# A change to a kernel

A Trainium2 kernel in Tile. Each change is traced through the code before it is run; then its result is given, and at the end why.

## The inputs

From the reference program:

~~~python
D_MODEL = 1024
BATCH = 1
SEQ = 128
DEPTH = 1
DEC_BATCH = 1
DEC_SEQ = 2048
PAST_LEN = 128
GRID_W = 64
EPS = 1e-6
A_WIDTH = D_MODEL // 2
A_HEADS = 4
A_DV = A_WIDTH // A_HEADS
A_KWIDTH = A_WIDTH // 2
A_DK = A_KWIDTH // A_HEADS
A_RANK = 16
A_TAU = 16.0
A_CHUNK = 64
B_WIDTH = D_MODEL // 4
B_KSIZE = 31
C_WIDTH = D_MODEL // 4
C_HEADS = 4
C_HEAD_DIM = C_WIDTH // C_HEADS
C_CHUNK = 128
MIX_WIDTH = A_WIDTH + B_WIDTH + C_WIDTH
D_FF = 4 * D_MODEL
N_MOD = 6
IN_SPLITS = (
    A_KWIDTH,
    2 * A_KWIDTH,
    2 * A_KWIDTH + A_WIDTH,
    2 * A_KWIDTH + 2 * A_WIDTH,
    2 * A_KWIDTH + 2 * A_WIDTH + 2 * A_RANK,
    2 * A_KWIDTH + 2 * A_WIDTH + 2 * A_RANK + 2 * B_WIDTH,
)
IN_WIDTH = 2 * A_KWIDTH + 2 * A_WIDTH + 2 * A_RANK + 2 * B_WIDTH + 2 * C_WIDTH
kernel_name = "hybrid_gla_conformer_gmlp_diffusion_step"
_drawn_inputs = setup_inputs
def setup_inputs(seed: int = 0) -> dict:
    key = jax.random.key(seed)
    ks = jax.random.split(key, 32)
    f32 = jnp.float32
    L = DEPTH
    def nrm(k, shape, scale):
        return jax.random.normal(k, shape, f32) * scale
    return {
        "x_prompt": nrm(ks[0], (BATCH, SEQ, D_MODEL), 1.0),
        "x_sample": nrm(ks[1], (DEC_BATCH, DEC_SEQ, D_MODEL), 1.0),
        "c": nrm(ks[2], (DEC_BATCH, D_MODEL), 1.0),
        "state_gla": nrm(ks[3], (DEC_BATCH, DEPTH, 2, A_HEADS, A_DK, A_DV), 1.0),
        "c_ctx": nrm(ks[4], (D_MODEL,), 1.0),
        "w_mod": nrm(ks[5], (L, D_MODEL, N_MOD * D_MODEL), 0.5 * D_MODEL ** -0.5),
        "b_mod": nrm(ks[6], (L, N_MOD * D_MODEL), 0.05),
        "norm1_g": 1.0 + nrm(ks[7], (L, D_MODEL), 0.05),
        "w_in": nrm(ks[8], (L, D_MODEL, IN_WIDTH), D_MODEL ** -0.5),
        "w_a_gate": nrm(ks[9], (L, 2, A_RANK, A_KWIDTH), A_RANK ** -0.5),
        "b_a_gate": nrm(ks[10], (L, 2, A_KWIDTH), 0.5),
        "a_norm_g": 1.0 + nrm(ks[11], (L, A_DV), 0.05),
        "w_dw": nrm(ks[12], (L, B_KSIZE, 1, B_WIDTH), B_KSIZE ** -0.5),
        "b_ln_g": 1.0 + nrm(ks[13], (L, B_WIDTH), 0.05),
        "b_ln_b": nrm(ks[14], (L, B_WIDTH), 0.05),
        "c_ln_g": 1.0 + nrm(ks[15], (L, C_WIDTH), 0.05),
        "c_ln_b": nrm(ks[16], (L, C_WIDTH), 0.05),
        "w_s": nrm(ks[17], (L, C_HEADS, C_CHUNK, C_CHUNK), C_CHUNK ** -0.5),
        "b_s": 1.0 + nrm(ks[18], (L, C_HEADS, C_CHUNK), 0.1),
        "w_out": nrm(ks[19], (L, MIX_WIDTH, D_MODEL), MIX_WIDTH ** -0.5),
        "norm2_g": 1.0 + nrm(ks[20], (L, D_MODEL), 0.05),
        "w_ff1": nrm(ks[21], (L, D_MODEL, D_FF), D_MODEL ** -0.5),
        "w_ff2": nrm(ks[22], (L, D_FF, D_MODEL), D_FF ** -0.5),
        "final_g": 1.0 + nrm(ks[23], (D_MODEL,), 0.05),
    }
def setup_inputs(seed=0):
    import zlib
    import numpy as np
    out = dict(_drawn_inputs(seed))
    spreads = {}
    factors = {'state_gla': 8.0,
     'a_norm_g': 6.779,
     'b_ln_g': 8.0,
     'b_ln_b': 8.0,
     'c_ln_g': 8.0,
     'c_ln_b': 8.0,
     'b_s': 5.139,
     'norm2_g': 4.658}
    for name, (base, spread) in spreads.items():
        noise = np.random.default_rng([zlib.crc32(name.encode()), seed]).standard_normal(out[name].shape)
        drawn = base * np.exp(spread * noise) if base else spread * noise
        out[name] = __import__('jax').numpy.asarray(drawn.astype(out[name].dtype))
    for name, factor in factors.items():
        out[name] = (out[name] * factor).astype(out[name].dtype)
    return out
~~~

## The kernel

This version passes the check below. Parts that the changes do not touch are left out, as marked.

~~~python
from contextlib import ExitStack
import concourse.bass as bass
import concourse.tile as tile
from concourse import mybir
from concourse.masks import make_identity
from concourse._compat import with_exitstack
F32 = mybir.dt.float32
F32R = mybir.dt.float32r
U32 = mybir.dt.uint32
AF = mybir.ActivationFunctionType
ALU = mybir.AluOpType
AX = mybir.AxisListType
PSUM = bass.MemoryType.PSUM
DRAM = bass.MemoryType.DRAM
P = 128
D = 1024
KD = D // P
NT = 17
NTOK = NT * P
H = 4
# ... lines 21 to 26 left out
DFF = 4096
# ... lines 28 to 37 left out
def tile_hybrid(
# ... lines 39 to 42 left out
    w_s, b_s, w_out, norm2_g, w_ff1, w_ff2, final_g,
    y_prompt, y_sample, new_state,
):
    nc = tc.nc
    V, S, G, T = nc.vector, nc.scalar, nc.gpsimd, nc.tensor
    ld = nc.sync
    st = nc.gpsimd
    def x_rows(t):
        return x_prompt[0] if t == 0 else x_sample[0, (t - 1) * P:t * P, :]
    def y_rows(t):
        return y_prompt[0] if t == 0 else y_sample[0, (t - 1) * P:t * P, :]
    def act(out, in_, func, scale=1.0, bias=0.0, **kw):
        return S.activation(out=out, in_=in_, func=func, scale=scale, bias=bias, **kw)
    def stt(out, in0, scalar, in1, op0, op1):
        return V.scalar_tensor_tensor(out=out, in0=in0, scalar=scalar, in1=in1, op0=op0, op1=op1)
    dram = ctx.enter_context(tc.tile_pool(name="dram", bufs=1, space=DRAM))
    hT_d = [dram.tile([P, 2, D], F32R, name=f"hT_d{t}") for t in range(NT)]
    qd_d = [dram.tile([P, 512], F32, name=f"qd_d{t}") for t in range(NT)]
    oi_d = [dram.tile([P, 512], F32, name=f"oi_d{t}") for t in range(NT)]
    ss_d = [dram.tile([P, 512], F32, name=f"ss_d{n}") for n in range(2 * NT)]
    mix_d = [dram.tile([P, KD, P], F32, name=f"mix_d{t}") for t in range(NT)]
    x1_d = [dram.tile([P, D], F32, name=f"x1_d{t}") for t in range(NT)]
    gate_d = dram.tile([2, 2, KD, P], F32, name="gate_d")
# ... lines 66 to 72 stand in the diff
    dec = const.tile([P, NT, H, 2], F32, name="dec")
    mhalf = const.tile([P, H], F32, name="mhalf")
    V.memset(mhalf, -0.5)
    modc = const.tile([P, 32, 2], F32, name="modc")
    cols = const.tile([P, NCOL], F32, name="cols")
    bm, blg, blb, clg, g2, ang = (cols[:, a:b] for a, b in ((0, 48), (56, 58), (58, 60), (60, 62), (62, 70), (70, 71)))
    rawp = ctx.enter_context(tc.tile_pool(name="rawp", bufs=1))
    psp = ctx.enter_context(tc.tile_pool(name="psp", bufs=4, space=PSUM))
    xps = ctx.enter_context(ExitStack())
    xpp = xps.enter_context(tc.tile_pool(name="xpp", bufs=1))
    wps = ctx.enter_context(ExitStack())
    wp = wps.enter_context(tc.tile_pool(name="wp", bufs=1))
    hbs = ctx.enter_context(ExitStack())
    hb = hbs.enter_context(tc.tile_pool(name="hb", bufs=2, side="right"))
    def raw():
        return rawp.tile([P, D], F32, tag="raw", name="raw", bufs=3)
    def xp_tile():
        return xpp.tile([P, 1536], F32, tag="xp", name="xp", bufs=3)
    def cacc():
        return rawp.tile([P, D], F32, tag="cacc", name="cacc", bufs=2)
    def wtile(dt=F32R):
        return wp.tile([P, D], dt, tag="w", name="w", bufs=23)
    def hunit():
        return hb.tile([P, 2, D], F32R, name="hb"), hb.tile([P, D], F32, name="hc")
    def zbank():
        return psp.tile([P, 512], F32, tag="z", name="z", bufs=4)
    def gbank():
        return psp.tile([P, 512], F32, tag="g", name="g", bufs=4)
    def mm(out, lhsT, rhs, start=True, stop=True, read=False):
        tc.keep_in_program_order(T.matmul(out, lhsT, rhs, start=start, stop=stop, skip_group_check=read))
    def tr(out, in_, idn=None):
        tc.keep_in_program_order(T.transpose(out, in_, ident if idn is None else idn))
    def ld_in_order(out, in_):
        tc.keep_in_program_order(ld.dma_start(out=out, in_=in_))
    def mm_units(cols, lhs, rhs, done, bank=zbank):
        box = []
        def unit(k):
            if k == 0:
                box.append(bank())
            lh, ll = lhs(k)
            rh, rl = rhs(k)
            mm3(box[0][:, 0:cols], lh, ll, rh, rl, k == 0, k == KD - 1)
            if k == KD - 1:
                done(box[0])
        return [lambda k=k: unit(k) for k in range(KD)]
    def weave(units, items):
        items = sorted(items, key=lambda it: it[0])
        for i, u in enumerate(units):
            while items and items[0][0] <= i:
                items.pop(0)[1]()
            u()
        for _, f in items:
            f()
    def rstd_of(out, ss, n, eps=EPS):
        V.tensor_scalar(out, ss, 1.0 / n, eps, op0=ALU.mult, op1=ALU.add)
        G.tensor_tensor(out=out, in0=out, in1=mhalf[:, 0:out.shape[-1]], op=ALU.pow)
    def gelu2(out, ps, tmp):
        act(tmp, ps, AF.Square)
        stt(tmp, tmp, GELU_A, ps, ALU.add, ALU.mult)
        act(tmp, tmp, AF.Tanh, scale=GELU_S)
        stt(out, tmp, 1.0, ps, ALU.add, ALU.mult)
    def split(hi, lo, src, order=lambda inst: None):
        order(S.copy(out=hi, in_=src))
        order(V.tensor_tensor(out=lo, in0=src, in1=hi.bitcast(F32), op=ALU.subtract))
    def mm3(ps, lh, ll, rh, rl, first, last, read=False):
        mm(ps, lh, rh, first, False, read)
        mm(ps, lh, rl, False, False, read)
        mm(ps, ll, rh, False, last, read)
    def load_pair(w, k0, c0, hi, lo):
        rw = raw()
        ld.dma_start(out=rw.rearrange("p (k n) -> p k n", k=2),
                     in_=w[0, k0 * P:(k0 + 2) * P, c0:c0 + 512].rearrange("(k p) n -> p k n", p=P))
        split(hi, lo, rw)
    def pairs(w, c0, last=None):
        out = []
        def step(kp):
            hi = wtile()
            lo = last() if last is not None and kp == KD // 2 - 1 else wtile()
            load_pair(w, 2 * kp, c0, hi, lo)
            out.append((hi, lo))
        return out, [lambda kp=kp: step(kp) for kp in range(KD // 2)]
    def of_pairs(prs):
        def rhs(k):
            cs_ = slice(k % 2 * 512, (k % 2 + 1) * 512)
            return prs[k // 2][0][:, cs_], prs[k // 2][1][:, cs_]
        return rhs
    def of_unit(hu, a=0):
        def lhs(k):
            ks = slice(k * P, (k + 1) * P)
            return hu[:, a, ks], hu[:, a + 1, ks]
        return lhs
    with ExitStack() as p1:
        cp = p1.enter_context(tc.tile_pool(name="cp1", bufs=1))
        sb = p1.enter_context(tc.tile_pool(name="sb1", bufs=2))
        cs = cp.tile([16, P], F32, name="cs")
        ld_in_order(out=cs[0:8], in_=c_ctx.rearrange("(k p) -> k p", p=P))
        ld_in_order(out=cs[8:16], in_=c[0].rearrange("(k p) -> k p", p=P))
        sg0 = cp.tile([16, P], F32, name="sg0")
        first = S.activation(out=sg0, in_=cs, func=AF.Tanh, scale=0.5)
        with tc.issue_after(first.ins):
            S.preload_act_table_set("natural_log_exp_and_others")
        V.tensor_scalar(sg0, sg0, 0.5, 0.5, op0=ALU.mult, op1=ALU.add)
        V.tensor_tensor(out=sg0, in0=sg0, in1=cs, op=ALU.mult)
        pc = gbank()
# ... lines 177 to 179 left out
        V.tensor_copy(out=sc[:, :, 0:2], in_=pc[:, 0:16].rearrange("p (c k) -> p k c", c=2))
        def prep_load(t, buf, tmp):
            xn = buf()[:, 0:D]
            (ld_in_order if t < 3 else ld.dma_start)(out=xn, in_=x_rows(t))
            ssq = sb.tile([P, 1], F32, name="ssq", bufs=4)
            act(tmp()[:, 0:D], xn, AF.Square, accum_out=ssq)
            rstd_of(ssq, ssq, D)
            V.tensor_scalar(xn, xn, ssq, None, op0=ALU.mult)
# ... lines 188 to 190 left out
        def prep_half(xn, hu, cd, half):
            pt = gbank()
            hu, hf = hu
            for kk in range(4):
                k = half * 4 + kk
                tr(pt[:, kk * P:(kk + 1) * P], xn[:, k * P:(k + 1) * P])
            for kk in range(4):
                k = half * 4 + kk
                o_, i_ = hf[:, k * P:(k + 1) * P], pt[:, kk * P:(kk + 1) * P]
                act(o_, i_, AF.Identity, scale=s1[:, k, cd:cd + 1], bias=sh1[:, k, cd:cd + 1])
            ks = slice(half * 512, (half + 1) * 512)
            split(hu[:, 0, ks], hu[:, 1, ks], hf[:, ks])
        def prep_start(q):
            pt = gbank()
# ... lines 205 to 209 left out
            def finish(t):
                hu, hf = hus[t]
                for kk in range(2):
                    k = 2 * q + kk
                    o_, i_ = hf[:, k * P:(k + 1) * P], pt[:, (2 * t + kk) * P:(2 * t + kk + 1) * P]
                    if kk:
                        r = V.tensor_scalar(o_, i_, s1[:, k, t:t + 1], sh1[:, k, t:t + 1], op0=ALU.mult, op1=ALU.add)
                    else:
                        r = act(o_, i_, AF.Identity, scale=s1[:, k, t:t + 1], bias=sh1[:, k, t:t + 1])
                    tc.keep_in_program_order(r)
                ks = slice(q * 256, (q + 1) * 256)
                split(hu[:, 0, ks], hu[:, 1, ks], hf[:, ks], tc.keep_in_program_order)
                if q % 2:
                    ks = slice(q // 2 * 512, (q // 2 + 1) * 512)
                    st.dma_start(out=hT_d[t][:, :, ks], in_=hu[:, :, ks])
            return finish
        def prep(t, xn):
            hu = hunit()
            def half(kh):
                prep_half(xn, hu, 0 if t == 0 else 1, kh)
                if kh == 1 and t < NT - 2:
                    st.dma_start(out=hT_d[t], in_=hu[0])
            return hu, [lambda: half(0), lambda: half(1)]
# ... lines 233 to 236 left out
        def load_w1(k):
            rw = xp_tile()
            ld_in_order(out=rw[:, 0:768], in_=w_in[0, k * P:(k + 1) * P, 0:768])
            ld_in_order(out=rw[:, 784:1040], in_=w_in[0, k * P:(k + 1) * P, 768:1024])
            for i, o in ((0, 768), (1, 1040)):
                G.tensor_copy(out=rw[:, o:o + 16], in_=rlr[:, k, i * 16:(i + 1) * 16])
            if k % 2 == 0:
                qkw.append((wtile(), wtile()))
            for i in range(4 * k, 4 * k + 4):
                if i % 3 == 0:
                    vw.append(wtile())
            def halves():
                for i in range(2):
                    split(v_piece(4 * k + 2 * i), v_piece(4 * k + 2 * i + 1), rw[:, 512 + i * 272:784 + i * 272],
                          tc.keep_in_program_order)
                qs = slice(k % 2 * 512, (k % 2 + 1) * 512)
                split(qkw[k // 2][0][:, qs], qkw[k // 2][1][:, qs], rw[:, 0:512], tc.keep_in_program_order)
# ... lines 254 to 261 left out
        def mod1(q):
# ... lines 263 to 271 left out
            def step(ks=range(KD)):
# ... lines 273 to 378 left out
        def gla1(t, banks=[zbank] * 3):
# ... lines 380 to 391 left out
            def qk_done(pz):
                qk = w["qk"] = sb.tile([P, 2, H, 2, DK], F32, name="qk", bufs=1)
                for a in (1, 0):
                    src = pz[:, a * 256:(a + 1) * 256].rearrange("p (h k) -> p h k", h=H).unsqueeze(2) \
# ... lines 396 to 400 left out
            units = (mm_units(272, lhs, v_rhs(0), v_done(0), banks[0]) + mm_units(272, lhs, v_rhs(1), v_done(1), banks[1])
# ... lines 402 to 469 left out
            def increments():
                pd = w["pd"] = [gbank() for _ in range(2)]
                for h in range(H):
                    hs = slice(h * P, (h + 1) * P)
# ... lines 474 to 478 left out
            def state(cc):
# ... lines 480 to 483 left out
                for h in range(H):
                    hs = slice(h * P, (h + 1) * P)
# ... lines 486 to 492 left out
                if n == 1:
                    for h in range(H):
                        hs = slice(h * P, (h + 1) * P)
# ... lines 496 to 522 left out
        units, early, late = gla1(0)
# ... lines 524 to 545 left out
        ld_in_order(out=rlr, in_=w_in[0, :, C_LR:C_LR + 32].rearrange("(k p) n -> p k n", p=P))
# ... lines 547 to 568 left out
        for t in range(1, NT):
            items = late
            if t == 1:
                units = units1[2 * KD:]
                items = list(zip((0, 3, 4.5), early + late[:1]))
                early = list(zip((1, 4), early1))
                late = (list(zip((1, 3, 5, 7, 10), late[1:])) + list(zip((5, 8, 15, 12, 17, 17), late1)))
            else:
                units, early, late = gla1(t)
                early = list(zip((16.5, 20), early))
            if t + 1 < NT:
                hus[t + 1], steps = prep(t + 1, xns[t + 1])
                items = items + list(zip((4, 6) if t == 1 else (3, 10.5), steps))
            if t + 2 < NT:
                xns[t + 2] = prep_load(t + 2, xp_tile, xp_tile)
            items = items + early
# ... lines 585 to 602 left out
        banks = []
        lhs = of_unit(hus[NT - 1][0])
        units = mm_units(512, lhs, of_pairs(gw), banks.append) + mm_units(512, lhs, of_pairs(uvw), banks.append)
# ... lines 606 to 608 left out
    for half in range(2):
# ... lines 610 to 616 left out
    def tunit(dt=F32R):
        return tp[0].tile([P, D], dt, tag="T", name="T", bufs=18)
    def gate_row(dst, g, cd):
        ld.dma_start(out=dst, in_=gate_d[g, cd:cd + 1].rearrange("o k p -> o (k p)").broadcast_to([P, D]))
# ... lines 621 to 629 left out
        ld_in_order(out=mt, in_=mix_d[t].rearrange("p k t -> p (k t)"))
        x1 = wtile(F32)
        ld_in_order(out=x1, in_=x_rows(t))
# ... lines 633 to 639 left out
    def out_proj(t):
# ... lines 641 to 645 left out
        tmp = raw() if t == 0 else wtile(F32) if t == NT - 1 else tunit(F32)
        def done(half):
            def f(pz):
                fs = slice(half * 512, (half + 1) * 512)
                V.tensor_tensor(out=tmp[:, fs], in0=pz, in1=g1rows[cd][:, fs], op=ALU.mult)
                V.tensor_tensor(out=x1[:, fs], in0=tmp[:, fs], in1=x1[:, fs], op=ALU.add)
                if half == 1:
                    st.dma_start(out=x1_d[t], in_=x1)
                    ssq = const.tile([P, 1], F32, name="ssq3", bufs=2)
# ... lines 655 to 661 left out
        units = []
        for half in range(2):
            units += mm_units(512, lhs, of_pairs(wo[half]), done(half))
        hs = []
# ... lines 666 to 691 left out
        V.tensor_tensor(out=cb[0][:, 1], in0=b12, in1=b11, op=ALU.subtract)
        V.tensor_tensor(out=cb[0][:, 0], in0=b22, in1=cb[0][:, 1], op=ALU.subtract)
        V.tensor_tensor(out=cb[1][:, 0], in0=b22, in1=b12, op=ALU.subtract)
        V.tensor_tensor(out=cb[1][:, 1], in0=b21, in1=cb[0][:, 0], op=ALU.subtract)
        st.dma_start(out=dst[:, 5, :, js], in_=b22)
        st.dma_start(out=dst[:, 2:4, :, js], in_=cb[0])
# ... lines 698 to 701 left out
    with ExitStack() as p2:
# ... lines 703 to 705 left out
        ld.dma_start(out=bsr, in_=b_s[0:1])
# ... lines 707 to 721 left out
        def mixing_const():
            pt = gbank()
            for h in range(H):
                o_ = pt[(h % 2) * 64:(h % 2 + 1) * 64, (h // 2) * P:(h // 2 + 1) * P]
# ... lines 726 to 736 left out
        class Conv:
# ... lines 738 to 746 left out
            def put(self, t, src):
                r = self.tiles.index(t) * P // self.rw
                n = P // self.rw
                for ct in range(2):
                    S.copy(out=self.xp[:, ct, r:r + n, PAD:PAD + self.rw],
                           in_=src[:, ct * P:(ct + 1) * P].rearrange("p (r w) -> p r w", r=n))
            def steps(self):
                nt = len(self.tiles) * P
                def tap(ct, w):
                    if ct == 0 and w == 0:
                        self.acc = cacc().rearrange("p (c n) -> p c n", c=2)
                    o_ = self.acc[:, ct, 0:nt].rearrange("p (r w) -> p r w", r=self.nr)
# ... lines 759 to 764 left out
                def norm(j):
                    js = slice(j * P, (j + 1) * P)
                    pc = gbank()
                    for ct in range(2):
                        tr(pc[:, ct * P:(ct + 1) * P], self.acc[:, ct, js])
                    tmp = raw()
                    yb = tmp[:, 0:256]
                    normalize(yb, pc[:, 0:256], EPS)
                    self.tmp[j] = tmp
                def silu(j):
                    t = self.tiles[j]
                    tmp = self.tmp[j]
# ... lines 777 to 791 left out
        class ConvQueue:
            def __init__(self):
                self.groups, self.due, self.slot, self.credit = [], [], 0, 0.0
            def add(self, conv):
                taps, norms = conv.steps()
                self.groups.append((conv.tiles, taps, norms))
            def tick(self, rate):
# ... lines 799 to 802 left out
                while self.groups:
                    tiles, taps, norms = self.groups[0]
# ... lines 805 to 824 left out
        def attn2(t):
# ... lines 826 to 828 left out
            else:
                hu = hunit()
                st.dma_start(out=hu[0], in_=hT_d[t])
            w = {}
            sg = sb2.tile([P, 512], F32, name="sg")
            def g_done(pz):
                act(sg, pz, AF.Tanh, scale=0.5)
                stt(sg, sg, 1.0, pz, ALU.add, ALU.mult)
# ... lines 837 to 840 left out
            def glu_done(pz):
                ag = w["ag"] = sb2.tile([P, 256], F32, name="ag")
                act(ag, pz[:, 256:512], AF.Tanh, scale=0.5)
                stt(ag, ag, 1.0, pz[:, 0:256], ALU.add, ALU.mult)
            qd = hu[1][:, 0:512].rearrange("p (h t) -> p h t", h=H)
            ld.dma_start(out=hu[1][:, 0:512], in_=qd_d[t])
            oi = hu[1][:, 512:1024]
            ld.dma_start(out=oi, in_=oi_d[t])
            rs = {}
            for cc in (1, 0):
                rs[cc] = sb2.tile([P, 512], F32, name="r", bufs=4)
                ld.dma_start(out=rs[cc], in_=ss_d[2 * t + cc])
            def scan(cc):
# ... lines 854 to 856 left out
                if t > 0:
                    if r_next is not None:
                        tn, cn = (n + 1) // 2, (n + 1) % 2
                        f = sb2.tile([P, H, P], F32, name="fs", bufs=1)[64:128]
                        G.tensor_tensor(out=f, in0=r_next[64:128].rearrange("p (h v) -> p h v", h=H),
                                        in1=dec[64:128, tn, :, cn:cn + 1].broadcast_to([64, H, P]), op=ALU.mult)
                        G.tensor_tensor(out=r[64:128].rearrange("p (h v) -> p h v", h=H), in0=f,
                                        in1=r[64:128].rearrange("p (h v) -> p h v", h=H), op=ALU.add)
# ... lines 865 to 868 left out
            def o_norm():
                po = gbank()
                for h in range(H):
                    hs = slice(h * P, (h + 1) * P)
                    for cc in range(2):
                        cs_ = slice(cc * CH, (cc + 1) * CH)
                        mm(po[cs_, hs], qd[:, h, cs_], rs[cc][:, hs])
                V.tensor_tensor(out=oi, in0=oi, in1=po, op=ALU.add)
                osq = sb2.tile([P, 512], F32, name="osq")
                s4 = sb2.tile([P, H], F32, name="s4")
                for h in range(H):
                    hs = slice(h * P, (h + 1) * P)
                    act(osq[:, hs], oi[:, hs], AF.Square, accum_out=s4[:, h:h + 1])
                rstd_of(s4, s4, DV)
                for h in range(H):
                    hs = slice(h * P, (h + 1) * P)
                    S.mul(osq[:, hs], oi[:, hs], s4[:, h:h + 1])
                w["on"] = osq
            def o_gate():
                V.tensor_tensor(out=oi, in0=w["on"], in1=sg, op=ALU.mult)
            def o_t():
                pt = gbank()
# ... lines 891 to 893 left out
                S.mul(oa, pt, ang[:, 0:1])
                st.dma_start(out=mix_d[t][:, 0:4, :], in_=oa.rearrange("p (h t) -> p h t", h=H))
            def gate():
                uv = w["uv"]
                pg = gbank()
                for h in range(H):
                    mm(pg[(h % 2) * 64:(h % 2 + 1) * 64, (h // 2) * P:(h // 2 + 1) * P],
                       uv[:, 256 + h * 64:256 + (h + 1) * 64], wsT[:, h, :])
                pu = gbank()
                for ct in range(2):
                    tr(pu[:, ct * P:(ct + 1) * P], uv[:, ct * P:(ct + 1) * P])
                oc = sb2.tile([P, 2, P], F32, name="oc")
                for ct in range(2):
                    stt(oc[:, ct, :], pg[:, ct * P:(ct + 1) * P], clg[:, ct:ct + 1], tcn[:, ct, :],
                        ALU.mult, ALU.add)
                V.tensor_tensor(out=oc, in0=oc, in1=pu[:, 0:256].rearrange("p (c n) -> p c n", c=2), op=ALU.mult)
                st.dma_start(out=mix_d[t][:, 6:8, :], in_=oc)
            def conv_in():
                nonlocal conv
                if conv is None or t not in conv.tiles:
                    conv = Conv([g for g in cgroups if t in g][0])
                pt = gbank()
                for ct in range(2):
                    tr(pt[:, ct * P:(ct + 1) * P], w["ag"][:, ct * P:(ct + 1) * P])
                conv.put(t, pt)
                if t == conv.tiles[0]:
                    cq.add(conv)
            return hu, [g_done, uv_done, glu_done], [scans, o_norm, o_gate, o_t], [gate, conv_in]
        def ticks(n, rate):
            return [(p_ + 0.5, lambda: cq.tick(rate / n)) for p_ in range(n)]
        stt(s2, modc[:, 2 * KD:3 * KD, :], 1.0, g2.unsqueeze(2).broadcast_to([P, KD, 2]), ALU.add, ALU.mult)
        glw, gl_steps = pairs(w_in, C_GLU, lambda: cp2.tile([P, D], F32R, name="wlast"))
        weights = [gw, uvw, glw]
        late = []
        for t in range(NT - 1, -1, -1):
            hu, done, early, late2 = attn2(t)
            lhs = of_unit(hu[0])
            if t == NT - 1:
                early[0]()
                for f, pz in zip(done, banks):
# ... lines 934 to 938 left out
                late = list(zip((0, 0.5, 1.5, 6.5, 5.0, 7, 13, 8.5), (mixing, tap_columns, early[1], mixing_const, early[2],
                                                            *late2, early[3])))
            else:
                units = sum([mm_units(512, lhs, of_pairs(w_), d_) for w_, d_ in zip(weights, done)], [])
                items = late + list(zip((7, 12.5, 17, 21) if t == NT - 2 else (0, 5.5, 13.5, 29), early)) + ticks(24, RATE2)
                if t == 0:
                    items += zip((8.5, 10.5, 13, 17.5, 17, 18.5, 20, 21.5), wo_steps)
                weave(units, items)
                late = list(zip((8, 6), late2))
        stage(NT - 1)
        staged[NT - 1, 0]()
        units, late3 = out_proj(NT - 1)
        weave(units, late + ticks(16, RATE3) + stages(NT - 2))
    hbs.close()
    tp.append(tps.enter_context(tc.tile_pool(name="tp", bufs=1, side="right", reuse_waits="tile")))
    hc = []
    TB = [{}, {}]
    def split_in_place(hi, lo, eng=V):
        S.copy(out=hi, in_=lo.bitcast(F32))
        eng.tensor_tensor(out=lo, in0=lo.bitcast(F32), in1=hi.bitcast(F32), op=ALU.subtract)
    def right_operand(g, i, kk, dst):
        unit = tunit if i < 4 else uunit
        hi, lo = unit(), unit()
        st.dma_start(out=lo.bitcast(F32).rearrange("p (k n) -> p k n", k=2), in_=tb_d[g][:, i, 2 * kk:2 * kk + 2])
        split_in_place(hi, lo, G if kk else V)
        dst[i, kk] = (hi, lo)
    for t in range(NT - 2, -1, -1):
        units, nxt_late = out_proj(t)
        if t == 0:
            hc += [tunit().rearrange("p (k t) -> p k t", k=KD) for _ in range(2)]
        items = late3 + ticks(16, RATE3) + stages(t - 1)
        if t in (3, 1):
            items += [(10 + 4 * kk, lambda kk=kk, i=(3 - t) // 2: right_operand(0, i, kk, TB[0])) for kk in range(2)]
        weave(units, items)
# ... lines 973 to 978 left out
    def uunit(dt=F32R):
        return fp.tile([P, D], dt, tag="u", name="u", bufs=12)
    def wunit(dt=F32R):
        return fp.tile([P, D], dt, tag="v", name="v", bufs=11)
    NP = DFF // 256
    def left_operand(i):
        w, rw, sf = {}, {}, {}
        def load(r):
            rw[r] = raw()
            ld.dma_start(out=rw[r].rearrange("p (k n) -> p k n", k=4),
                         in_=w_ff1[0, r * 512:(r + 1) * 512, i * 256:(i + 1) * 256].rearrange("(k p) n -> p k n", p=P))
        def plain(r):
            hi, lo = wunit(), wunit()
            split(hi, lo, rw[r])
            w[r] = [x.rearrange("p (k f n) -> p k f n", k=4, f=2) for x in (hi, lo)]
        def sums(r):
            a1, a2 = (rw[x].rearrange("p (k f n) -> p k f n", k=4, f=2) for x in range(2))
            sf[r] = cacc()
            s_ = sf[r].rearrange("p (k f n) -> p k f n", k=4, f=2)
            if r == 0:
                V.tensor_tensor(out=s_[:, :, 0], in0=a1[:, :, 1], in1=a2[:, :, 1], op=ALU.add)
                V.tensor_tensor(out=s_[:, :, 1], in0=s_[:, :, 0], in1=a1[:, :, 0], op=ALU.subtract)
            else:
                s2_ = sf[0].rearrange("p (k f n) -> p k f n", k=4, f=2)[:, :, 1]
                V.tensor_tensor(out=s_[:, :, 0], in0=a1[:, :, 0], in1=a1[:, :, 1], op=ALU.subtract)
                V.tensor_tensor(out=s_[:, :, 1], in0=a2[:, :, 0], in1=s2_, op=ALU.subtract)
        def mixed(r):
            hi, lo = wunit(), wunit()
            split(hi, lo, sf[r])
            w[2 + r] = [x.rearrange("p (k f n) -> p k f n", k=4, f=2) for x in (hi, lo)]
        return w, [lambda: load(0), lambda: load(1), lambda: plain(0), lambda: plain(1),
                   lambda: sums(0), lambda: mixed(0), lambda: sums(1), lambda: mixed(1)]
    LEFT = ((0, 0), (1, 0), (2, 1), (2, 0), (3, 0), (3, 1), (1, 1))
    def ff1_units(g, i, w, tb):
        za, zc, gb = zbank(), zbank(), gbank()
# ... lines 1014 to 1020 stand in the diff
            stt(x, x, 0.0, x, ALU.max, ALU.mult)
        def comb(out, a, b, op):
            G.tensor_tensor(out=out, in0=a, in1=b, op=op)
        def after(p):
            if p == 0:
                S.copy(out=f00, in_=za)
            elif p == 1:
                V.tensor_tensor(out=f00, in0=f00, in1=gb, op=ALU.add)
                square(f00)
# ... lines 1030 to 1045 stand in the diff
                V.tensor_tensor(out=f10, in0=f10, in1=f10, op=ALU.mult)
                comb(fz[:, 1], f10, fy[:, 0], ALU.subtract)
                st.dma_start(out=dst[:, 0:2], in_=fx)
                st.dma_start(out=dst[:, 4:7], in_=fz)
        def unit(p, k):
            r, f = LEFT[p]
            th, tl = tb[p, k // 2]
            ks = slice(k % 2 * 512, (k % 2 + 1) * 512)
            mm3(bank[p], w[r][0][:, k, f], w[r][1][:, k, f], th[:, ks], tl[:, ks],
                k == 0 and p in (0, 1, 3), k == 3, p != 1)
            if k == 3:
                after(p)
        return [lambda p=p, k=k: unit(p, k) for p in range(7) for k in range(4)]
    def ff1_context(i, w):
        box = []
        def unit(k):
            if k == 0:
                box.append(gbank())
            hi, lo = (x[:, k % 4].rearrange("p f n -> p (f n)") for x in w[k // 4])
            mm3(box[0][:, 0:256], hc[0][:, k], hc[1][:, k], hi, lo, k == 0, k == KD - 1)
            if k == KD - 1:
                box.append(const.tile([P, 256], F32, name="fci", bufs=1))
                S.copy(out=box[1], in_=box[0][:, 0:256])
        def turn():
            pt = gbank()
            for f in range(2):
                tr(pt[:, f * P:(f + 1) * P], box[1][:, f * P:(f + 1) * P])
            fo = const.tile([P, 256], F32, name="fco", bufs=2)
            act(fo, pt[:, 0:256], AF.Relu)
            V.tensor_tensor(out=fo, in0=fo, in1=fo, op=ALU.mult)
            st.dma_start(out=fc_d[i // 2][:, i % 2], in_=fo.rearrange("p (f n) -> p f n", f=2))
        return [lambda k=k: unit(k) for k in range(KD)], turn
    ORDER = [(i, kk) for i in range(7) for kk in range(2)]
    w, steps = left_operand(0)
    steps[0]()
    steps[1]()
    steps[2]()
    for i, kk in ORDER[4:6]:
        right_operand(0, i, kk, TB[0])
    for f in steps[3:6]:
        f()
    for i, kk in ORDER[6:8]:
        right_operand(0, i, kk, TB[0])
    for f in steps[6:]:
        f()
# ... lines 1091 to 1111 stand in the diff
            items = []
            if g == 0:
                more, nxt_turn = ff1_context(i, w)
                units = units + more
                if turn is not None:
                    items.append((5, turn))
                turn = nxt_turn
            elif i == 0:
                items.append((5, turn))
            if (g, i) == (0, 0):
                items += [(12, late3[0][1]), (20, late3[1][1])]
# ... lines 1123 to 1130 stand in the diff
    fps.close()
    gp = ctx.enter_context(tc.tile_pool(name="gp", bufs=1, reuse_waits="tile"))
    CP = 2
    NC_ = NP // CP
    ya, yl, norms, ctr = {}, {}, [], [0]
    def ounit(dt=F32R):
# ... lines 1137 to 1157 stand in the diff
        g, ts = b // 2, slice(b % 2 * 256, b % 2 * 256 + 256)
        ps = slice(2 * n, min(2 * n + 2, 7))
        s = f_d[c][g][:, ps, :, ts].rearrange("p a q n -> p (a q) n")
        x = operand(s, ounit if n < 3 else sunit)
        for a in range(s.shape[1]):
            out[2 * n + a // 2, a % 2] = [y[:, a * 256:a * 256 + 256] for y in x]
    def fc_operand(c, out):
        x = operand(fc_d[c].rearrange("p q f n -> p (q f) n"), sunit)
        for q in range(2):
            for f in range(2):
# ... lines 1168 to 1246 stand in the diff
            mm3(bank, lh, ll, *w2[p, q], q == 0 and p in (0, 1, 3), q == CP - 1, p != 1)
# ... lines 1248 to 1307 stand in the diff
        'w_s', 'b_s', 'w_out', 'norm2_g', 'w_ff1', 'w_ff2', 'final_g']
_OUTS = [((1, 128, 1024), 'float32'), ((1, 2048, 1024), 'float32'), ((1, 1, 2, 4, 64, 128), 'float32')]
def kernel(**inputs):
    import numpy as _np
    import concourse.bacc as _bacc
    import concourse.tile as _tile
    from concourse import mybir as _mybir
    from concourse.bass_utils import run_bass_kernel_spmd as _run
    nc = _bacc.Bacc("TRN2", target_bir_lowering=False, num_devices=1)
    arrays, args = {}, []
    for name in _INS:
        a = _np.ascontiguousarray(inputs[name])
        arrays[f"in_{name}_dram"] = a
        args.append(nc.dram_tensor(f"in_{name}_dram", a.shape, _mybir.dt.from_np(a.dtype), kind="ExternalInput").ap())
    for i, (shape, dtype) in enumerate(_OUTS):
        dt = _mybir.dt.from_np(_np.dtype(dtype))
        args.append(nc.dram_tensor(f"out_{i}_dram", shape, dt, kind="ExternalOutput").ap())
    with _tile.TileContext(nc) as tc:
        tile_hybrid(tc, *args)
    r = _run(nc, [arrays], core_ids=[0])
    return tuple(r.results[0][f"out_{i}_dram"] for i in range(len(_OUTS)))
~~~

## The check

Each version is built for the chip and then run in the instruction-level simulator with its race detector on. The run must end, and the outputs must be finite and agree with the reference within bounds. A version can fail by a data race, a semaphore race, a deadlock, NaN or inf, wrong values, a read of memory that it has not written, or a refusal by the build. The simulator fills memory that was never written with NaN and refuses most reads of bytes that still belong to an earlier tile. Tile gives a tile its slot at its first write; tiles of one tag take their slots in the order in which the code first writes them, while other ready work may be reordered; a deadlock over slots is found when the kernel is built. The race detector takes semaphore waits and drains, with what follows from them, as order. Queue order serves between TensorE's matmuls and transposes, except in the row-tile case below; on another engine it does not order a compute instruction's write after an earlier compute instruction's read, whatever the distance. It also counts as data races, when nothing orders them, two engines on one PSUM bank and 32-partition quadrant, reads included; two matmuls from different row tiles of one tiling mode into one bank and quadrant; and two Pool instructions in which different Q7 cores both read or both write the same 16 partitions, the cores being counted from each operand's start partition. A wait on an engine's compute instruction covers its earlier compute instructions. Most reads of SBUF or PSUM bytes last written under another tensor's name are refused, padding included.

## Change 1, to the kernel above

~~~diff
--- before.py
+++ after.py
@@ -66,7 +66,7 @@
     tb_d = [dram.tile([P, 7, 4, 512], F32, name=f"tb_d{g}") for g in range(2)]
     f_d = [[dram.tile([P, 7, 2, 512], F32, name=f"f_d{c}_{g}") for g in range(2)] for c in range(DFF // 512)]
     fc_d = [dram.tile([P, 2, 2, P], F32, name=f"fc_d{c}") for c in range(DFF // 512)]
-    w2_d = [dram.tile([P, 2, 2, D], F32, name=f"w2_d{c}") for c in range(DFF // 512)]
+    w2_d = [dram.tile([P, 2, 7, 512], F32, name=f"w2_d{c}") for c in range(DFF // 512)]
     const = ctx.enter_context(tc.tile_pool(name="const", bufs=1))
     ident = const.tile([P, P], F32, name="ident")
     make_identity(nc, ident)
@@ -1014,7 +1014,7 @@
         fx = xf.tile([P, 2, 512], F32, tag="fx", name="fx", bufs=2)
         fy = xf.tile([P, 2, 512], F32, tag="fy", name="fy", bufs=1)
         fz = xf.tile([P, 3, 512], F32, tag="fz", name="fz", bufs=1)
-        f00, f10, f01, f11 = fx[:, 0], fx[:, 1], fz[:, 0], fz[:, 2]
+        f00, f10, f01, f11 = fx[:, 0], fx[:, 1], fy[:, 1], fz[:, 2]
         bank = (za, gb, za, zc, za, zc, za)
         dst = f_d[i // 2][g][:, :, i % 2]
         def square(x):
@@ -1030,16 +1030,16 @@
             elif p == 2:
                 S.copy(out=f01, in_=za)
             elif p == 3:
-                S.copy(out=f11, in_=zc)
+                S.copy(out=fy[:, 0], in_=zc)
             elif p == 4:
-                V.tensor_tensor(out=f11, in0=f11, in1=za, op=ALU.add)
+                V.tensor_tensor(out=f11, in0=fy[:, 0], in1=za, op=ALU.add)
                 square(f11)
             elif p == 5:
                 V.tensor_tensor(out=f01, in0=f01, in1=zc, op=ALU.add)
                 square(f01)
+                comb(fz[:, 0], f00, f01, ALU.subtract)
                 comb(fy[:, 1], f01, f11, ALU.add)
                 comb(fy[:, 0], fy[:, 1], f00, ALU.subtract)
-                comb(fz[:, 0], f00, f01, ALU.subtract)
                 st.dma_start(out=dst[:, 2:4], in_=fy)
             else:
                 act(f10, za, AF.Relu)
@@ -1091,21 +1091,28 @@
     for i, kk in ORDER[8:]:
         right_operand(0, i, kk, TB[0])
     turn = None
-    def w2_prep(i, unit):
+    def w2_prep(i, unit, g2):
         box = []
+        d_ = w2_d[i // 2][:, i % 2]
         def load():
             for f in range(2):
                 box.append(unit())
-                ld.dma_start(out=box[f], in_=w_ff2[0, (2 * i + f) * P:(2 * i + f + 1) * P, :])
+                ld_in_order(out=box[f], in_=w_ff2[0, (2 * i + f) * P:(2 * i + f + 1) * P, :])
+        def gate():
+            for x in box:
+                G.tensor_tensor(out=x, in0=x, in1=g2, op=ALU.mult)
+            st.dma_start(out=d_[:, 0], in_=box[0][:, 0:512])
+            for f, p in ((0, 1), (1, 5)):
+                st.dma_start(out=d_[:, p], in_=box[1][:, f * 512:f * 512 + 512])
         def step():
             (x, y), (z, w) = ((b[:, 0:512], b[:, 512:]) for b in box)
-            G.tensor_tensor(out=w, in0=w, in1=y, op=ALU.subtract)
-            G.tensor_tensor(out=y, in0=y, in1=x, op=ALU.subtract)
-            G.tensor_tensor(out=x, in0=w, in1=x, op=ALU.add)
+            G.tensor_tensor(out=y, in0=w, in1=y, op=ALU.subtract)
+            G.tensor_tensor(out=x, in0=y, in1=x, op=ALU.add)
+            G.tensor_tensor(out=w, in0=w, in1=x, op=ALU.subtract)
             G.tensor_tensor(out=z, in0=z, in1=x, op=ALU.subtract)
-            for f in range(2):
-                st.dma_start(out=w2_d[i // 2][:, i % 2, f], in_=box[f])
-        return load, step
+            for p, o in ((2, x), (4, y), (3, w), (6, z)):
+                st.dma_start(out=d_[:, p], in_=o)
+        return load, gate, step
     for g in range(2):
         for i in range(NP):
             units = ff1_units(g, i, w, TB[g])
@@ -1123,8 +1130,11 @@
             if (g, i) != (1, NP - 1):
                 w, steps = left_operand((i + 1) % NP)
                 items += zip((0, 0.5, 5.5, 10.5, 13.5, 17.5, 18.5, 25.5), steps)
+            if g == 1 and i == 3:
+                g2f = raw()
+                gate_row(g2f, 1, 1)
             if g == 1 and i in (4, 8):
-                items += zip((3, 12), w2_prep(i // 4 - 1, lambda: tunit(F32)))
+                items += zip((3, 10, 22), w2_prep(i // 4 - 1, lambda: tunit(F32), g2f))
             if (g, i) == (0, NP - 1):
                 items += [(4 * p + 4.5 + kk, lambda p=p, kk=kk: right_operand(1, p, kk, TB[1])) for p, kk in ORDER]
             weave(units, items)
@@ -1137,21 +1147,18 @@
         return gp.tile([P, D], dt, tag="o", name="o", bufs=24)
     def sunit(dt=F32R):
         return gp.tile([P, 512], dt, tag="s", name="s", bufs=6)
-    def operand(src, unit, via=None):
+    def split_two(hi, lo, src):
+        ctr[0] += 1
+        S.copy(out=hi, in_=src)
+        (G if ctr[0] % 2 else V).tensor_tensor(out=lo, in0=src, in1=hi.bitcast(F32), op=ALU.subtract)
+    def operand(src, unit):
         hi, lo = unit(), unit()
-        lv = lo.bitcast(F32) if via is None else via()
+        lv = lo.bitcast(F32)
         ld_in_order(out=lv.rearrange("p (a n) -> p a n", a=src.shape[1]), in_=src)
-        ctr[0] += 1
-        S.copy(out=hi, in_=lv)
-        (G if ctr[0] % 2 else V).tensor_tensor(out=lo, in0=lv, in1=hi.bitcast(F32), op=ALU.subtract)
+        split_two(hi, lo, lv)
         return hi, lo
     def w2_operand(c, p, out):
-        if p in (0, 1, 5):
-            s = w_ff2[0, CP * c * 256:CP * (c + 1) * 256, 512 * (p == 5):512 * (p == 5) + 512]                 .rearrange("(q f p) n -> f p q n", f=2, p=P)[int(p in (1, 5))]
-        else:
-            row, half = {2: (0, 0), 3: (0, 1), 4: (1, 1), 6: (1, 0)}[p]
-            s = w2_d[c][:, :, row, 512 * half:512 * half + 512]
-        x = operand(s, ounit, raw if p in (0, 1, 5) else None)
+        x = operand(w2_d[c][:, :, p], ounit)
         for q in range(CP):
             out[p, q] = [y[:, q * 512:(q + 1) * 512] for y in x]
     def f_operand(c, b, n, out):
@@ -1168,79 +1175,50 @@
                 out[f, q] = [y[:, (2 * q + f) * P:(2 * q + f + 1) * P] for y in x]
     fgr = cacc()
     ld.dma_start(out=fgr, in_=final_g.unsqueeze(0).broadcast_to([P, D]))
-    g2rows = {1: cacc()}
-    gate_row(g2rows[1], 1, 1)
-    def put(c, t, hs, bank, first):
-        last = c == NC_ - 1
-        if last:
-            if t not in yl:
-                yl[t] = ounit(F32)
-            o_ = yl[t][:, hs]
-        else:
-            if t not in ya:
-                ya[t] = tunit(F32)
-            o_ = ya[t][:, hs]
-        if first and (last or c == 0):
-            S.copy(out=o_, in_=bank)
-        else:
-            V.tensor_tensor(out=o_, in0=o_, in1=bank, op=ALU.add)
-    xs = {}
-    def whole(c, t, h, eng=G):
-        fs = slice(h * 512, (h + 1) * 512)
-        y = ya[t]
-        if c == NC_ - 2:
-            if t not in xs:
-                xs[t] = raw()
-                ld_in_order(out=xs[t], in_=x1_d[t])
-            V.tensor_tensor(out=y[:, fs], in0=y[:, fs], in1=g2rows[min(t, 1)][:, fs], op=ALU.mult)
-            eng.tensor_tensor(out=y[:, fs], in0=xs[t][:, fs], in1=y[:, fs], op=ALU.add)
-        elif c == NC_ - 1:
-            tmp = yl[t][:, fs]
-            if (t, 0) not in xs:
-                xs[t, 0] = const.tile([P, 2], F32, name="ssq4", bufs=6)
-            ssq = xs[t, 0]
-            V.tensor_tensor(out=tmp, in0=tmp, in1=g2rows[min(t, 1)][:, fs], op=ALU.mult)
-            eng.tensor_tensor(out=y[:, fs], in0=y[:, fs], in1=tmp, op=ALU.add)
-            act(tmp, y[:, fs], AF.Square, accum_out=ssq[:, h:h + 1])
+    g2r = cacc()
+    gate_row(g2r, 1, 1)
+    left, right = slice(0, 512), slice(512, 1024)
+    def tiles_of(b):
+        return [NT - 1 - 8 * (b // 2) - 4 * (b % 2) - 2 * j for j in range(2)]
+    def residual(b):
+        for t in sum([[e, e - 1] for e in tiles_of(b)], []):
+            ya[t] = tunit(F32)
+            ld_in_order(out=ya[t], in_=x1_d[t])
+    def square(t, h):
+        if t not in yl:
+            yl[t] = const.tile([P, 2], F32, name="ssq4", bufs=8)
+        fs = (left, right)[h]
+        act(raw4[0][:, fs], ya[t][:, fs], AF.Square, accum_out=yl[t][:, h:h + 1])
     def norm(t):
-        y, ssq = ya[t], xs[t, 0]
+        y, ssq = ya[t], yl[t]
         V.tensor_tensor(out=ssq[:, 0:1], in0=ssq[:, 0:1], in1=ssq[:, 1:2], op=ALU.add)
         rstd_of(ssq[:, 0:1], ssq[:, 0:1], D)
-        for i in range(2):
-            fs = slice(i * 512, (i + 1) * 512)
+        for fs in (left, right):
             stt(y[:, fs], y[:, fs], ssq[:, 0:1], fgr[:, fs], ALU.mult, ALU.mult)
             ld.dma_start(out=y_rows(t)[:, fs], in_=y[:, fs])
-    left, right = slice(0, 512), slice(512, 1024)
     def ff2_units(c, b, F, w2):
-        units = []
         banks = {}
-        tt = [NT - 1 - 8 * (b // 2) - 4 * (b % 2) - 2 * j for j in range(2)]
+        tt = tiles_of(b)
+        last = c == NC_ - 1
         def after(p, j):
             za, zc, gb = banks[j]
             e, o = tt[j], tt[j] - 1
             bank = (za, gb, za, zc, za, zc, za)[p]
-            t, hs, first = ((e, left, 1), (e, left, 0), (e, right, 1), (o, right, 1), (o, right, 0),
-                            (e, right, 0), (o, left, 1))[p]
-            put(c, t, hs, bank, first)
-            if p == 1:
-                whole(c, e, 0)
-            elif p == 4:
-                whole(c, o, 1)
-            elif p == 5:
-                whole(c, e, 1)
-            elif p == 6:
-                whole(c, o, 0)
-            if c == NC_ - 1 and p in (1, 2, 3, 4) and norms:
+            t, h = ((e, 0), (e, 0), (e, 1), (o, 1), (o, 1), (e, 1), (o, 0))[p]
+            y = ya[t][:, (left, right)[h]]
+            V.tensor_tensor(out=y, in0=y, in1=bank, op=ALU.add)
+            if last and p in (1, 4, 5, 6):
+                square(t, h)
+            if last and norms and (p < 5 or b == 3):
                 norm(norms.pop(0))
-            if c == NC_ - 1 and p in (5, 6):
-                norms.append(e if p == 5 else o)
+            if last and p in (5, 6):
+                norms.append(t)
         def unit(p, j, q):
-            if p == 0 and q == 0:
-                banks[j] = [zbank(), None, None]
-            if p == 1 and q == 0:
-                banks[j][2] = gbank()
-            if p == 3 and q == 0:
-                banks[j][1] = gbank()
+            if q == 0:
+                if p == 0:
+                    banks[j] = [zbank(), None, None]
+                elif p in (1, 3):
+                    banks[j][3 - (p + 1) // 2] = gbank()
             za, zc, gb = banks[j]
             bank = (za, gb, za, zc, za, zc, za)[p]
             lh, ll = (x[:, j * P:(j + 1) * P] for x in F[p, q])
@@ -1248,60 +1226,70 @@
             if q == CP - 1:
                 after(p, j)
         return [lambda p=p, j=j, q=q: unit(p, j, q) for p in range(7) for j in range(2) for q in range(CP)]
-    def ff2_context(c, F, w2):
+    yc = [zbank(), zbank()]
+    def context(c, b, Fc):
         box = []
-        def unit(n, q):
-            if n == 0 and q == 0:
-                box.extend([zbank(), gbank()])
-            bank = box[n == 1]
-            mm3(bank, *F[n % 2, q], *w2[(0, 1, 3, 5)[n], q], q == 0 and n < 2, q == CP - 1, n != 1)
-            if q < CP - 1 or n == 2:
-                return
-            put(c, 0, right if n == 3 else left, bank, n != 1)
-            if n:
-                whole(c, 0, n // 2, V)
-        return [lambda n=n, q=q: unit(n, q) for n in range(4) for q in range(CP)]
-    w2, F = {}, {}
+        def load():
+            rw = raw()
+            k = 2 * CP * c + b
+            ld_in_order(out=rw, in_=w_ff2[0, k * P:(k + 1) * P, :])
+            box.extend([ounit(), ounit()])
+            split_two(*box, rw)
+        def unit(h):
+            hs = (left, right)[h]
+            mm3(yc[h], *Fc[b % 2, b // 2], box[0][:, hs], box[1][:, hs], c + b == 0, (c, b) == (NC_ - 1, 3), True)
+            if (c, b) == (NC_ - 1, 3):
+                tmp = yl[0, 1]
+                V.tensor_tensor(out=tmp[:, hs], in0=yc[h], in1=tmp[:, hs], op=ALU.mult)
+                V.tensor_tensor(out=ya[0][:, hs], in0=ya[0][:, hs], in1=tmp[:, hs], op=ALU.add)
+                square(0, h)
+                if h:
+                    norms.append(0)
+        return load, [lambda: unit(0), lambda: unit(1)]
+    w2, F, Fc = {}, {}, {}
     for n, p in ((0, 0), (None, 1), (1, 2), (None, 3), (2, 4), (None, 5), (3, 6)):
         if n is not None:
             f_operand(0, 0, n, F)
         w2_operand(0, p, w2)
+        if p == 0:
+            residual(0)
+    fc_operand(0, Fc)
+    raw4 = []
     for c in range(NC_):
-        w2n, F0 = {}, {}
-        if c == NC_ - 2:
-            g2rows[0] = tunit(F32)
-            gate_row(g2rows[0], 1, 0)
+        w2n, F0, Fcn = {}, {}, {}
         more = c + 1 < NC_
-        for b in range(5):
+        if not more:
+            raw4.append(raw())
+            ya[0], yl[0, 1] = tunit(F32), tunit(F32)
+            ld_in_order(out=ya[0], in_=x1_d[0])
+            gate_row(yl[0, 1], 1, 0)
+        for b in range(4):
             items, Fn = [], {}
-            units = ff2_units(c, b, F, w2) if b < 4 else ff2_context(c, F, w2)
+            units = ff2_units(c, b, F, w2)
+            cload, cunits = context(c, b, Fc)
+            units[16:16] = cunits
+            items.append((3, cload))
             def fl(at, ns, cb, out):
                 return [(x, lambda n=n: f_operand(*cb, n, out)) for x, n in zip(at, ns)]
-            def wl(at, ps):
-                return [(x, lambda p=p: w2_operand(c + 1, p, w2n)) for x, p in zip(at, ps)] if more else []
+            def wl(c_, at, ps, out):
+                return [(x, lambda p=p: w2_operand(c_, p, out)) for x, p in zip(at, ps)]
             if b < 3:
-                items += fl((1, 9, 17, 21), range(4), (c, b + 1), Fn)
-            elif b == 3:
-                items.append((0.5, lambda: fc_operand(c, Fn)))
-                if more:
-                    items += fl((1, 9, 17, 21.5), range(4), (c + 1, 0), F0)
-                items += wl((13, 21), (1, 2))
-            else:
-                items += wl((0.5, 1.5, 3, 5), (4, 6, 3, 5))
-            if b < 2 and more:
-                items += zip((3, 8), w2_prep(CP * (c + 1) + b, raw))
-            if b == 2:
-                items += wl((5,), (0,))
+                items += fl((1, 9, 18.5, 23), range(4), (c, b + 1), Fn)
+            elif more:
+                items += fl((1, 9, 18.5, 23), range(4), (c + 1, 0), F0)
+                items += wl(c + 1, (6, 11, 14, 20, 25), (0, 1, 2, 3, 4), w2n)
+                items.append((26, lambda: fc_operand(c + 1, Fcn)))
+            if b == 0 and c > 0:
+                items += wl(c, (0.5, 5), (5, 6), w2)
+            if c == 0 and b < 3:
+                items.append((8, lambda: residual(b + 1)))
+            if b in (0, 1) and more:
+                items += zip((6, 12, 26), w2_prep(CP * (c + 1) + b, raw, g2r))
             weave(units, items)
-            if b == 4:
-                if c == NC_ - 1:
-                    for t in norms:
-                        norm(t)
-                    norm(0)
-                F = F0
-            else:
-                F = Fn
-        w2 = w2n
+            F = F0 if b == 3 else Fn
+        w2, Fc = w2n, Fcn
+    for t in norms:
+        norm(t)
     tps.close()
 _INS = ['x_prompt', 'x_sample', 'c', 'state_gla', 'c_ctx', 'w_mod', 'b_mod', 'norm1_g', 'w_in',
         'w_a_gate', 'b_a_gate', 'a_norm_g', 'w_dw', 'b_ln_g', 'b_ln_b', 'c_ln_g', 'c_ln_b',
~~~

### Trace

1. The hunks, in order.
- `w2_d` grows to `[P, 2, 7, 512]`, one slot per product p.
- `f01` moves from `fz[:, 0]` to `fy[:, 1]`.
- `after` in `ff1_units`: p=3 stages in `fy[:, 0]`, and `comb(fz[:, 0], ...)` moves first.
- `w2_prep` gains `gate` and a new `step`; it writes seven `d_` slots.
- FF1 loop: `g2f = raw()` at (g, i) = (1, 3), read at i = 4 and i = 8; tag "raw", bufs 3.
- `operand` loses `via`; `w2_operand` reads `w2_d` only.
- `put` and `whole` give way to `residual` (tag "T"), `square` (`raw4`, "ssq4" bufs 8) and direct adds into `ya`.
- `context` uses `yc`, two "z" banks held throughout; `b` runs over 4; tags "o", "s", "raw".

2. FF1 rewiring. p=2 writes `fy[:, 1]`, p=3 writes `fy[:, 0]`, p=4 forms `f11` in `fz[:, 2]`. At p=5 `fz[:, 0] = f00 - f01` is taken before `comb(fy[:, 1], f01, f11, ALU.add)` overwrites `f01`. Then `fy[:, 0] = fy[:, 1] - f00`. The staging value in `fy[:, 0]` was consumed at p=4. All three results equal the old ones, and the tile dependencies order the accesses.

3. `w2_prep` algebra, with x, y, z, w the original quarters.
- Old slots: p2 = w−y+x, p3 = y−x, p4 = w−y, p6 = z−p2, p0 = x, p1 = z, p5 = w.
- New: y' = w−y is p4; x' = y'+x is p2; w' = w−x' = y−x is p3; z' = z−x' is p6.
- `gate` stores p0 = x, p1 = z, p5 = w before `step` overwrites them.
- All seven slots are written. The p2 operand serves both halves, which raises the question of the gate. Gating multiplies W2's columns before the combinations are formed, so the identity holds for the gated matrix.

4. PSUM "z", bufs 4. `yc` is first written at `units[16:16]` of (0, 0), after both za banks (units 0 and 2). That makes four slots. At b=1 the two za banks reuse those released at p=6 of b=0. Tag "g" takes four per block (gb, zc for two j). The index `3 - (p + 1) // 2` gives 2 for p=1 and 1 for p=3, as before. The "z" count fits exactly.

5. Tag "raw" in FF1, bufs 3. `left_operand` takes two per i, `rw[0]` and `rw[1]`, live until `sums(1)` at item 18.5. `g2f` is held from i=3 to the `gate` of i=8, so 2+1 = 3. In program order `raw()` for `g2f` comes before the `weave` of i=3; the `rw` tiles of the previous trip are already dead. Each later pair waits only on the previous pair's `sums(1)`, which stands earlier in the code. No cycle arises here.

6. Tag "raw" in FF2. `cload` takes one at item 3, freed by `split_two`. `w2_prep` takes two at item 6, held to `step` at 26. The peak is 2. In the last c, `raw4` holds one and `more` is false, so no `w2_prep` runs.

7. Tag "T", bufs 18, at the FF1 call. With g=1, `TB[1]` keeps i<4 operands: 4×2×2 = 16 tiles. `hc` is dead after g=0, which leaves two for `box`; the allocation count is unchanged. In FF2 `ya` takes 16 tiles during c=0, and at the last c `ya[0]` and `yl[0, 1]` make 18. The limit is met exactly.

8. Tag "o", bufs 24, c=0, b=0. The preamble loads f n=0..2 (6 tiles) and w2 p=0..6 (14): 20. The inserted context units shift p=4..6 to indices 18–29.
- Item 1: f n0 for b=1 gives 22.
- Item 3: `cload` gives 24.
- After unit 7 the old n0 (p0, p1) is dead: 22. Item 9 gives 24.
- After unit 15 the old n1 is dead; after 17 the context `box` is dead: 20. Item 18.5 gives 22.
- After unit 25 the old n2 is dead: 20.
The same holds for b=1 and b=2.

9. Tag "o", b=3 with `more`. Start 20.
- Item 1: 22. Item 3: 24. Unit 3 frees w2 p0: 22.
- Item 6 (new p0): 24. Unit 7 frees p1 and F n0: 20.
- Item 9: 22. Item 11: 24. It runs before unit 11, which frees p2: 22.
- Item 14: 24. Unit 15 frees p3 and n1: 20. Unit 17 frees `box`: 18.
- Items 18.5 and 20: 22. Unit 21 frees p4: 20. Item 25: 22. Unit 25 frees p5 and n2: 18. Unit 29 frees p6: 16.
At the next b=0: item 0.5 gives 18, item 1 gives 20, item 3 gives 22, item 5 gives 24. Unit 7 frees n0 only: 22, and the pattern of step 8 follows. The peak is 24, never more.

10. Tag "s", bufs 6. It holds F n3 (2), `Fc` (2), and the next n3 at item 23 (2): 6. At b=3, `Fc` dies at unit 17. So item 23 gives 4 and `fc_operand` at 26 gives 6, which the six slots hold.

11. DRAM order. `w2_d[c+1]` is written by `w2_prep(2(c+1)+b)` at b = 0, 1, and read at b=3 and at the next b=0. `w2_d[0]` is written at i = 4, 8 of FF1. The lambdas over `b` and `c` run inside the same `weave`. The context row `k = 4c + b` pairs with `Fc[b % 2, b // 2]`, i.e. row 2q+f = b, which matches the old pairing.

12. In-order loads on the sync queue. Does a blocked load hold back a load it depends on? Each slot counted above is freed by earlier code, so no cycle forms. `residual(0)` waits on T slots freed by the end of FF1.

13. "ssq4", bufs 8, last c. Each block creates 4 tiles. The four norms of the previous block pop at p=0 (two) and p=1 (two); new tiles appear at p=1 and p=4. At b=3, tile 0 adds one at unit 16. The peak stays under 8. Every `norm` is appended after both halves are squared: e after p5, o after p6. `yl[0, 1]` is a tuple key, so `square(0, h)` still creates `yl[0]`. `raw4[0]` is write-only scratch.

14. `yc` accumulation. `start` is set only at c+b = 0, each half in its own bank. The Trainium skill page "PSUM — Partial Sum Buffer" states that a first matmul clears bits only in its own bank, so other groups leave `yc` intact. The final multiply takes one PSUM input on VectorE. GpSimd touches SBUF only. The new tiles add little space.

15. Weighing. No fault follows from the printed lines. The riskiest point is tag "o" at exactly 24, closed by the frees counted in steps 8 and 9, and next `g2f` filling the third "raw" slot. The in-place overwrite after the `gate` stores is ordered by tile dependencies. A pass is forecast.

Verdict before the run: it passes the check (chance of passing: 70 in 100).

### Result

The version passed the check.

## Why change 1 passed

A near version read memory that it had not written, or went out of bounds:

~~~text
RuntimeError: Attempt to read data for sbuf tensor ssq4_19505 (id: 1970) accessed memory that's uninitialized
~~~

From that version to this one:

~~~diff
--- before.py
+++ after.py
@@ -1186,5 +1186,5 @@
             ld_in_order(out=ya[t], in_=x1_d[t])
     def square(t, h):
-        if (t, 0) not in yl:
+        if t not in yl:
             yl[t] = const.tile([P, 2], F32, name="ssq4", bufs=8)
         fs = (left, right)[h]
~~~

The easiest place to break is the guard in `square`, which allocates the sum-of-squares tile once per token tile. In this version `if t not in yl:` tests the same key that `yl[t] = const.tile([P, 2], F32, name="ssq4", bufs=8)` stores. The first call for t therefore creates the tile, and the second call reuses it. Each call's `accum_out=yl[t][:, h:h + 1]` fills one column. In the last c, `square` runs for e at p=1 (h=0) and p=5 (h=1), and for o at p=4 (h=1) and p=6 (h=0). `norms.append(t)` follows only at p = 5 and 6, so `norm` adds `ssq[:, 0:1]` and `ssq[:, 1:2]` after both are written.

The near version tested `(t, 0) not in yl`. The only tuple key ever stored is `yl[0, 1]`, so that test is always true. The second call allocates a fresh `ssq4` tile, overwrites `yl[t]` and writes one column of it. `norm` then reads the other, unwritten column. This matches the message, which names `ssq4_19505` as "uninitialized". The message names no instruction, but `norm` is the only printed code that reads an `ssq4` tile, and its first add reads both columns. The rule comes from the code and the message: both columns must be written under one tile before the add. The pass is a simulator result; a chip was not run.

The trace in hindsight. The forecast was right. Step 13 decided it: both halves are squared before `norms.append`, and `yl[0, 1]` does not collide with key 0. It left unstated that one tile must serve both halves.

Step 13, "The peak stays under 8", is true, though it gives no number. At b=1, j=0 creates a tile before its p=1 pop, while two earlier norms are still pending, which makes 3. In program order the live count peaks at 4, at b=3 as well, where `norm(0)` pops at p=4, j=0.

Step 9 omits item 23, which uses tag "s" and leaves its count intact.

Steps 5 and 7 rested partly on left-out lines. The build settles that the "o", "T", "s", "z" and "raw" counts produce no slot deadlock.

To carry over. When a rewrite re-keys a dictionary that allocates a tile on first use, check that the membership test uses the key that the assignment stores, and that every column a later instruction reads is written in that same tile.
